# A change to a kernel

A Trainium2 kernel in raw Bass. Each change is traced through the code before it is run; then its result is given, and at the end why.

## The inputs

From the reference program:

~~~python
D_MODEL = 1024
BATCH = 1
SEQ = 1024
DEPTH = 1
PLE_DIM = 256
HG_WIDTH = D_MODEL // 2
HG_KDIM = 128
HG_HEADS = HG_WIDTH // HG_KDIM
HG_VDIM = HG_WIDTH // HG_HEADS
HG_CHUNK = 64
FOX_WIDTH = D_MODEL // 2
FOX_HDIM = 64
FOX_HEADS = FOX_WIDTH // FOX_HDIM
FOX_BLOCK = 128
D_FF = 4 * D_MODEL
N_IN = 4 * HG_WIDTH + 3 * FOX_WIDTH + FOX_HEADS + 2 * D_MODEL
LN_EPS = 1e-5
RMS_EPS = 1e-6
DEEPNORM_ALPHA = (2.0 * DEPTH) ** 0.25
DEEPNORM_BETA = (8.0 * DEPTH) ** -0.25
kernel_name = "hybrid_hgrn2_fox_deepnorm_block"
_drawn_inputs = setup_inputs
def setup_inputs(seed: int = 0) -> dict:
    key = jax.random.key(seed)
    ks = jax.random.split(key, 20)
    f32 = jnp.float32
    nrm = lambda k, shape, s: jax.random.normal(k, shape, f32) * s
    beta = DEEPNORM_BETA
    return {
        "x": nrm(ks[0], (BATCH, SEQ, D_MODEL), 1.0),
        "p": nrm(ks[1], (DEPTH, BATCH, SEQ, PLE_DIM), 1.0),
        "ln0_g": 1.0 + nrm(ks[2], (D_MODEL,), 0.02),
        "ln0_b": nrm(ks[3], (D_MODEL,), 0.02),
        "w_in": nrm(ks[4], (DEPTH, D_MODEL, N_IN), D_MODEL ** -0.5),
        "hg_lb": nrm(ks[5], (DEPTH + 1, HG_WIDTH), 1.0),
        "hg_norm_g": 1.0 + nrm(ks[6], (DEPTH, HG_WIDTH), 0.02),
        "fox_fb": jnp.linspace(1.0, 4.0, FOX_HEADS, dtype=f32)[None, :] + nrm(ks[7], (DEPTH, FOX_HEADS), 0.1),
        "w_a": nrm(ks[8], (DEPTH, HG_WIDTH, D_MODEL), beta * HG_WIDTH ** -0.5),
        "w_b": nrm(ks[9], (DEPTH, FOX_WIDTH, D_MODEL), beta * FOX_WIDTH ** -0.5),
        "w_o": nrm(ks[10], (DEPTH, D_MODEL, D_MODEL), beta * D_MODEL ** -0.5),
        "ln1_g": 1.0 + nrm(ks[11], (DEPTH, D_MODEL), 0.02),
        "ln1_b": nrm(ks[12], (DEPTH, D_MODEL), 0.02),
        "w_ff1": nrm(ks[13], (DEPTH, D_MODEL, D_FF), beta * D_MODEL ** -0.5),
        "w_ff2": nrm(ks[14], (DEPTH, D_FF, D_MODEL), beta * D_FF ** -0.5),
        "w_pg": nrm(ks[15], (DEPTH, D_MODEL, D_MODEL), D_MODEL ** -0.5),
        "w_p": nrm(ks[16], (DEPTH, PLE_DIM, D_MODEL), beta * PLE_DIM ** -0.5),
        "ln2_g": 1.0 + nrm(ks[17], (DEPTH, D_MODEL), 0.02),
        "ln2_b": nrm(ks[18], (DEPTH, D_MODEL), 0.02),
    }
def setup_inputs(seed=0):
    import zlib
    import numpy as np
    out = dict(_drawn_inputs(seed))
    spreads = {}
    factors = {'ln0_g': 2.819,
     'ln0_b': 2.917,
     'hg_lb': 6.58,
     'hg_norm_g': 30.343,
     'ln1_g': 7.846,
     'ln1_b': 8.111,
     'ln2_g': 23.703,
     'ln2_b': 23.957,
     'fox_fb': 2.685,
     'w_pg': 3.901}
    for name, (base, spread) in spreads.items():
        noise = np.random.default_rng([zlib.crc32(name.encode()), seed]).standard_normal(out[name].shape)
        drawn = base * np.exp(spread * noise) if base else spread * noise
        out[name] = __import__('jax').numpy.asarray(drawn.astype(out[name].dtype))
    for name, factor in factors.items():
        out[name] = (out[name] * factor).astype(out[name].dtype)
    return out
~~~

## The kernel

This version passes the check below. Parts that the changes do not touch are left out, as marked.

~~~python
from contextlib import ExitStack
import numpy as np
import concourse.bass as bass
from concourse import mybir
F32 = mybir.dt.float32
F32R = mybir.dt.float32r
BF16 = mybir.dt.bfloat16
U8 = mybir.dt.uint8
ALU = mybir.AluOpType
ACT = mybir.ActivationFunctionType
P = 128
S = 1024
D = 1024
KD = D // P
TT = S // P
HALF = 512
HG = 512
NHG = 4
FX = 512
NFX = 8
NPAIR = 4
# ... lines 22 to 29 left out
C_FQ, C_FK, C_FV, C_FF = 2048, 2560, 3072, 3584
C_GA, C_GB = 3592, 4616
CHUNKS = []
def _plan():
    add = CHUNKS.append
# ... lines 35 to 40 left out
        add(("in", C_HQ + 128 * (n + 1)))
        add(("in", C_HF + 128 * (n + 1)))
# ... lines 43 to 56 stand in the diff
    for m in range(8):
        add(("ab", 128 * m))
    for _ in range(2):
# ... lines 60 to 65 left out
C_VFX = 20
# ... lines 67 to 72 left out
SPARE = 2
WHI, WLO = 3, 7
XHI, XLO = 11, 19
PG_X, PG_G0, PG_B0 = 27, 38, 39
# ... lines 77 to 85 stand in the diff
PG_MIX = 11
PG_R, PG_G1, PG_B1, PG_PTH, PG_PTL, PG_PRAW = (19, 20, 51), 21, 22, 23, 25, 19
# ... lines 88 to 90 left out
EARLY_SLOT = [(10, 4), (8, 5), (10, 4), (10, 4)]
# ... lines 92 to 95 left out
SLOT = {1: 11, 2: 12, 5: 8, 6: 5, 3: 9, 7: 21, 4: 22}
# ... lines 97 to 102 left out
FW_SLOT = [(0, 1), (2, 3), (11, 12), (8, 5), (9, 21), (22, 19)]
PG_RS = 31
# ... lines 105 to 111 stand in the diff
    LAST_IN[_c] = max([b for b in range(_c) if PARTS[b] == PARTS[_c]], default=None)
HI_BY_ACT = range(C_O + 4, C_O + 16)
HG_LEAD = 12
NPG, NPAIRS = 4, 20
# ... lines 116 to 123 left out
AT = {e: n for n, e in enumerate(SEQ)}
DONE = {e: 2 * NPG + n + 1 for n, e in enumerate(SEQ)}
# ... lines 126 to 161 left out
def block_kernel(nc, x, p, ln0_g, ln0_b, w_in, hg_lb, hg_norm_g, fox_fb, w_a, w_b, w_o, ln1_g, ln1_b,
                 w_ff1, w_ff2, w_pg, w_p, ln2_g, ln2_b, c_ident, c_causal, c_masks,
                 h_scratch, c_scratch, pw_scratch, acc_scratch, act_scratch, out):
    with ExitStack() as ctx:
        sb = lambda name, shape, dt: ctx.enter_context(nc.sbuf_tensor(name, shape, dt))
        sem = lambda name: ctx.enter_context(nc.semaphore(name))
# ... lines 168 to 179 left out
        def F(page, off=0, n=1024):
            t, at = f32_pages[page + off // 1024]
            return t[:, at + off % 1024:at + off % 1024 + n]
        def R(page, off=0, n=1024):
            t, at = f32r_pages[page]
            return t[:, at + off:at + off + n]
        ident = sb("ident", [P, P], F32)
# ... lines 187 to 203 left out
        nmx = sb("nmx", [P, 2, 1], F32)
        psm = sb("psm", [P, 4, 1], F32)
        rinv = sb("rinv", [P, 2, 1], F32)
        dense = [ctx.enter_context(nc.psum_tensor(f"dense{i}", [P, 2 * HALF], F32)) for i in range(2)]
        mixA = ctx.enter_context(nc.psum_tensor("mixA", [P, 2 * HALF], F32))
        mixB = ctx.enter_context(nc.psum_tensor("mixB", [P, 2 * HALF], F32))
# ... lines 210 to 217 left out
        w_hi, w_hi_act, w_split = sem("w_hi"), sem("w_hi_act"), sem("w_split")
        mm_done = sem("mm_done")
# ... lines 220 to 223 left out
        v_ready = sem("v_ready")
# ... lines 225 to 227 left out
        eb_exp, qe_ready = sem("eb_exp"), sem("qe_ready")
        kd_sub, kd_exp, kd_ready, kt_turned, kt_done = (
            sem("kd_sub"), sem("kd_exp"), sem("kd_ready"), sem("kt_turned"), sem("kt_done"))
# ... lines 231 to 234 left out
        fq_ready, fk_ready = sem("fq_ready"), sem("fk_ready")
        c_lin, c_abs, c_log, c_ready, c_stored = (
            sem("c_lin"), sem("c_abs"), sem("c_log"), sem("c_ready"), sem("c_stored"))
        negc_in = [sem("negc_in0"), sem("negc_in1")]
        qk_done, x_ready, nmx_ready, p_ready, p_turned, pt_done, pv_done, o_ready = (
# ... lines 240 to 246 stand in the diff
        mix_ready = sem("mix_ready")
        pe_in, pe_turned, pe_hi, pe_split = sem("pe_in"), sem("pe_turned"), sem("pe_hi"), sem("pe_split")
# ... lines 249 to 269 left out
        fw_in, acc_in, AFTER_X = x_in[0:6], x_in[6:8], 16
        early_in, fr_in, AFTER_W0, AFTER_EARLY = w0_landed, w0_landed, 32, 64
# ... lines 272 to 277 stand in the diff
            SET.append((1 - SET[-1] if SET else 0) if on is None else on)
            BANK.append(0)
            earlier = [j for j in range(len(FREED)) if SET[j] == SET[-1]]
            BEFORE.append(earlier[-1] if earlier else None)
            for c in range(chunk - 3, chunk + 1) if name[0] in ("vhg", "vfx") else (chunk,):
                USED_BY[c] = len(FREED)
            FREED.append(freed)
            CHUNK_OF.append(chunk)
        for t in range(TT):
            job(("vhg", t), C_VHG + 3, (v_ready, t + 1))
        job(("f", 0), 4, (f_exp, 1))
        job(("q", 0), 5, (q_ready, 1))
        for n in range(NHG):
            c = 6 + 3 * n
            job(("g", n), c, (gate_ready, n + 1))
            if n < NHG - 1:
                job(("q", n + 1), c + 1, (q_ready, n + 2))
# ... lines 295 to 308 stand in the diff
            job(("B", m), C_AB + m, (b_used, m + 1))
        for h in range(2):
            for m in range(KD):
                job(("mix", h, m), C_O + 8 * h + m, (mix_ready, 8 * h + m + 1))
        for m in range(KD):
            job(("pw", m), C_PW + m // 4, (pw_ready, m + 1))
# ... lines 315 to 321 stand in the diff
        w_views = {"in": kview(w_in), "o": kview(w_o), "pg": kview(w_pg), "p": kview(w_p),
                   "ff1": kview(w_ff1), "ff2": kview(w_ff2), "a": kview(w_a), "b": kview(w_b)}
# ... lines 324 to 329 stand in the diff
            v = F(page, off, HALF).rearrange("q (a n) -> q a n", n=2 * m)
            return v[:, :, 0:m], v[:, :, m:2 * m], v[:, :, m - 1:m]
# ... lines 332 to 340 left out
        def x_part(i, k, lo):
# ... lines 342 to 347 left out
        def slot_half(q, i, lo, view_=None):
# ... lines 349 to 365 left out
        def _(sp):
            def load_chunk(c):
                kind, at = CHUNKS[c][0], CHUNKS[c][-1]
# ... lines 369 to 378 left out
                for dst, s in zip(k4, src):
                    if len(s.shape) == 3:
                        dst = dst.rearrange("q (k n) -> q k n", k=s.shape[1])
                    sp.dma_start(dst, s).then_inc(landed, 16)
            def load_negc(hh):
                if hh >= 2:
                    sp.wait_ge(x_ready, 8 * (hh - 1))
                sp.dma_start(F(PG_NEGC[hh % 2]), row(c_scratch[hh, :])).then_inc(negc_in[hh % 2], 16)
            sp.dma_start(F(PG_X), x_t[0]).then_inc(x_in[0], 16)
            for c in range(C_END):
# ... lines 389 to 392 left out
                if c == 5:
                    sp.dma_start(F(PG_T3, 0, P), c_causal).then_inc(consts_in, 16)
                    sp.dma_start(F(PG_T2), c_masks.rearrange("q a n -> q (a n)")).then_inc(consts_in, 16)
                    with nc.allow_non_contiguous_dma(reason="a few hundred words, once"):
# ... lines 397 to 399 left out
                        sp.dma_start(fb[0:NFX, :], fox_fb.rearrange("a h -> h a")).then_inc(cols_in, 16)
                if c == 25:
                    sp.wait_ge(c_ready, 1)
                    sp.dma_start(c_scratch[:, :], F(PG_CROW)[0:NFX, :]).then_inc(c_stored, 16)
# ... lines 404 to 411 stand in the diff
                                 p.rearrange("l a (t q) d -> q (l a t) d", q=P)).then_inc(pe_in, 16)
                    sp.dma_start(F(PG_G1), row(ln1_g[0, :])).then_inc(rows1_in, 16)
# ... lines 414 to 428 left out
            def load_pair(q):
                w, at = (w_views["pg"], 256 * q) if q < NPG else (w_views["ff1"], 256 * (q - NPG))
# ... lines 431 to 435 left out
                for i in range(2):
                    sp.dma_start(as4(F(PG_RW[q % 2] + i)), w[:, 4 * i:4 * i + 4, at:at + 256]).then_inc(rw_in[q % 2], 16)
# ... lines 438 to 448 left out
            def block_of(h, d, m, k):
                at = 256 * d + P * (m - 1)
# ... lines 451 to 510 left out
            last = NPAIRS - 1
# ... lines 512 to 549 left out
        def _(pool):
            for j in (2, 3):
# ... lines 552 to 559 stand in the diff
                elif LAST_IN[c] is not None:
                    pool.wait_ge(mm_done, USED_BY[LAST_IN[c]] + 1)
                elif c == 19:
                    pool.wait_ge(kt_turned, 2 * NHG)
                    pool.wait_ge(y_done, 2 * (NHG - 1))
                elif c == 24:
                    pool.wait_ge(o_done, 2 * NHG)
                if c not in HI_BY_ACT:
                    nc.gpsimd.tensor_copy(R(hi), F(RAW + c % 2)).then_inc(w_hi, 1)
                    pool.wait_ge(w_hi, c - 3 if c < HI_BY_ACT[0] else c - 3 - len(HI_BY_ACT))
                for at in (0, HALF):
                    ins = nc.gpsimd.tensor_tensor(R(lo, at, HALF), F(RAW + c % 2, at, HALF),
                                                  R(hi, at, HALF).bitcast(F32), ALU.subtract)
                ins.then_inc(w_split, 1)
            PT = nc.gpsimd.tensor_tensor
            for t in range(4, TT - 1):
                tt = slice((t - 4) * P, (t - 3) * P)
                pool.wait_ge(t_sum, 3 * (t - 4) + 2)
                PT(tr_all[:, 12:16, tt], x_raw[:, 4:8, tt], tr_all[:, 4:8, tt], ALU.subtract).then_inc(t4_sum, 1)
                for k in range(0, 16, 4):
                    pool.wait_ge(t_hi, t - 3 if t < 6 else 2 + k // 4 + 1)
                    PT(t_lo_all[:, k:k + 4, tt], tr_all[:, k:k + 4, tt], t_hi_all[:, k:k + 4, tt].bitcast(F32),
                       ALU.subtract).then_inc(t_split, 1)
# ... lines 583 to 591 left out
            def weight_sum(q, i):
                pool.wait_ge(rw_in[q % 2], 32 * (q // 2 + 1))
                slot_free(q, i)
                raw = lambda j: as4(F(SLOT[j], HALF, HALF))
# ... lines 596 to 631 left out
            for n, r in enumerate(BY_ACT):
                o = F(PG_OUT + r % 4)
                pool.wait_ge(ln2_z, n + 1)
                for at in (0, HALF):
                    cols = slice(at, at + HALF)
# ... lines 637 to 639 left out
                for at in (0, HALF):
                    cols = slice(at, at + HALF)
# ... lines 642 to 644 left out
        def _(pe):
            mm = nc.tensor.matmul
# ... lines 647 to 665 left out
            def feature_job(name, col, stride, acts_hi, acts_lo, ready=None, cut=halves):
                j = JOB[name]
                begin(j)
                hi, lo = PARTS[CHUNK_OF[j]]
# ... lines 670 to 672 left out
                for k in range(K):
                    if ready is not None:
                        pe.wait_ge(ready[0], ready[1](k))
                    at = col + k * stride
# ... lines 677 to 699 left out
            for t in range(TT + 1):
                if t < TT:
                    dst = (mixA, mixB)[t % 2]
# ... lines 703 to 714 left out
            def hg_step(n, i):
# ... lines 716 to 742 left out
                elif i < 20:
# ... lines 744 to 746 left out
                    pe.wait_ge(v_ready, TT)
# ... lines 748 to 751 left out
                elif i < 22:
                    hf = i - 20
                    pe.wait_ge(st_ready, 2 * n + hf + 1)
                    pe.wait_ge(qe_ready, n + 1)
                    pe.wait_ge(pred_done, 16 * n + 16)
                    for c in range(4 * hf, 4 * hf + 4):
                        o = bankM[2 + hf][:, (c % 4) * P:(c % 4 + 1) * P]
                        ins = mm(o, vtile(PG_VHG, c)[:, n * P:(n + 1) * P], F(PG_S, c * P, P),
                                 start=True, stop=c == 0)
                        if c:
                            ins = mm(o, F(PG_ST, c * P, P), F(PG_T1, c * P, P), start=False, stop=True)
                    ins.then_inc(o_done, 1)
                else:
                    hf = i - 22
                    pe.wait_ge(sq_done, 2 * n + hf + 1)
                    mm(bankM[hf], mean_w[:, :], F(PG_T3, hf * HALF, HALF), start=True,
                       stop=True).then_inc(rms_done, 1)
            def dense_stream(names):
# ... lines 770 to 776 stand in the diff
                    hg_step(*divmod(step - HG_LEAD, 24))
            for _ in stream:
                pass
# ... lines 780 to 841 stand in the diff
                for name, hi, lo, first in (("A", PG_YAH, PG_YAL, 0), ("B", PG_YBH, PG_YBL, 4)):
                    for _ in feature_job((name, m), first * P, P, [R(hi + k) for k in range(4)],
                                         [R(lo + k) for k in range(4)],
                                         (y_split, lambda k: first + k + 1) if m == 0 else None):
# ... lines 846 to 852 stand in the diff
                                                  F(PG_PRAW + t // 4, (t % 4) * PLE + k * P, P), ident[:, :])
                    ins.then_inc(pe_turned, 1)
            def turn_mix(t):
# ... lines 856 to 860 left out
                for k in range(KD):
                    ins = nc.tensor.transpose(mixA[:, k * P:(k + 1) * P], F(PG_MIX + k, t * P, P), ident[:, :])
# ... lines 863 to 892 left out
            def seven(o, page, i):
                for k in range(4):
                    hi, lo = R(page, k * P, P), R(page, HALF + k * P, P)
# ... lines 896 to 946 left out
            def down(w, cols):
# ... lines 948 to 957 left out
                for j in range(8):
# ... lines 959 to 965 left out
                    hi, lo = R(slot[0], j * P, P), R(slot[1], j * P, P)
# ... lines 967 to 991 left out
        def _(act):
            A = nc.scalar.activation
# ... lines 994 to 1011 left out
            def store_values(page, name, t, count):
                done(act, name, t)
                nc.scalar.copy(vtile(page, t), out_of(name, t)[:, 0:HG]).then_inc(v_ready, 1)
# ... lines 1015 to 1028 left out
            def neg_exp(page, sem_, *name):
                done(act, *name)
                A(F(page), out_of(*name)[:, :], ACT.Exp, scale=-1.0).then_inc(sem_, 1)
# ... lines 1032 to 1053 left out
            def scaled_copy(page, sem_, scale, *name):
                done(act, *name)
                nc.scalar.mul(F(page), out_of(*name)[:, :], scale).then_inc(sem_, 1)
            act.wait_ge(lb_mx, 1)
            A(lbt[:, 2:4, :], lbt[:, 0:2, :], ACT.Exp).then_inc(lb_exp, 1)
# ... lines 1059 to 1071 left out
            for n in range(NHG):
                nxt = n + 1
                q_page, b_page = PG_HQ + nxt % 2, PG_HB + nxt % 2
                for hl in range(14):
                    act.wait_ge(ab_sub, 14 * n + hl + 1)
                    ab = F(PG_AB + (hl % 4) // 2, (hl % 2) * HALF, HALF)
                    A(ab, ab, ACT.Exp).then_inc(ab_exp, 1)
                    if hl < 2:
                        act.wait_ge(kt_turned, 2 * n + hl + 1)
                        nc.scalar.copy(F(PG_KT, hl * HALF, HALF), bankM[hl]).then_inc(kt_done, 1)
                    elif hl == 2:
# ... lines 1083 to 1089 stand in the diff
                        sig_exp(q_page, "q", nxt)
                    elif hl == 5:
# ... lines 1092 to 1105 left out
                else:
                    scaled_copy(PG_FK, fk_ready, 1.0, "fk", 0)
                for hf in range(2):
                    act.wait_ge(o_done, 2 * n + hf + 1)
                    A(F(PG_T3, hf * HALF, HALF), bankM[2 + hf], ACT.Square).then_inc(sq_done, 1)
                if nxt < NHG:
# ... lines 1112 to 1115 left out
                for hf in range(2):
                    t3 = F(PG_T3, hf * HALF, HALF)
                    act.wait_ge(rms_done, 2 * n + hf + 1)
                    own_step(A(t3, bankM[hf], ACT.Ln, bias=eps[:, 1:2]))
# ... lines 1120 to 1161 stand in the diff
            for i in range(3, 15):
                sigmoid(G_PAGES[i], gx_exp, "gx", i)
            done(act, "gx", 15)
# ... lines 1165 to 1172 stand in the diff
            nc.scalar.preload_act_table_set("natural_log_exp_and_others")
            def pe_parts():
                for k in range(2):
                    act.wait_ge(pe_turned, k + 1)
                    nc.scalar.copy(R(PG_PTH + k), (mixA, mixB)[k][:, :]).then_inc(pe_hi, 1)
            def h1_high(t):
                cols = slice(t * P, (t + 1) * P)
                mixed = mixB[:, :].rearrange("q (k n) -> q k n", k=KD)
                act.wait_ge(h1_turned, t + 1)
                nc.scalar.copy(x_raw[:, :, cols], mixed).then_inc(h1_raw, 1)
                if t < 4:
                    nc.scalar.copy(b_hi[:, :, cols], mixed).then_inc(h1_hi, 1)
                else:
                    act.wait_ge(h1_raw, t + 1)
                    nc.scalar.copy(b22_hi_all[:, :, (t - 4) * P:(t - 3) * P], x_raw[:, 4:8, cols]).then_inc(b22_hi, 1)
            def t_high(t):
# ... lines 1189 to 1191 left out
                nc.scalar.copy(t_hi_all[:, :, tt], tr_all[:, :, tt]).then_inc(t_hi, 1)
            for h in range(2):
                for m in range(KD):
                    done(act, "mix", h, m)
                    nc.scalar.copy(F(PG_MIX + m, h * HALF, HALF),
                                   out_of("mix", h, m)[:, 0:HALF]).then_inc(mix_ready, 1)
                    c = C_O + 8 * h + m + 4
                    if c in HI_BY_ACT:
                        act.wait_ge(w_landed[c % 2], 32 * (c // 2 - 1))
                        nc.scalar.copy(R(PARTS[c][0]), F(RAW + c % 2)).then_inc(w_hi_act, 1)
# ... lines 1202 to 1272 left out
            for t in (6, 7):
                for n in range(4):
# ... lines 1275 to 1278 left out
                    cols = slice((t - 4) * P, (t - 3) * P)
# ... lines 1280 to 1310 left out
            last = NPAIRS - 1
# ... lines 1312 to 1360 left out
            for r in range(TT):
# ... lines 1362 to 1367 left out
                A(F(PG_OUT + r % 4), dense[r % 2][:, :], ACT.Identity, scale=rstd[:, r % 2, 2:3],
                  bias=rstd[:, r % 2, 1:2]).then_inc(ln2_z, 1)
        @block.vector
        def _(dve):
# ... lines 1372 to 1401 left out
            def low_part(lo_all, hi_all, src, t):
                cols = slice(t * P, (t + 1) * P)
# ... lines 1404 to 1468 left out
            def level_sub(n, hl):
                m, hf = 64 >> (hl // 2), hl % 2
                early, late, mid = level_views(PG_HB + n % 2, hf * HALF, m)
                to_early, to_late, _ = level_views(PG_AB + (hl % 4) // 2, (hl % 2) * HALF, m)
# ... lines 1473 to 1477 left out
            def level_mul(n, hl):
                m, hf = 64 >> (hl // 2), hl % 2
                early, late, _ = level_views(PG_AB + (hl % 4) // 2, (hl % 2) * HALF, m)
# ... lines 1481 to 1491 left out
            def states(n, u):
                dve.wait_ge(upd_done, 2 * n + u + 1)
                last = min(4 * u + 4, TT - 1) - 1
# ... lines 1495 to 1516 left out
            for n in range(NHG):
                for i in range(19):
# ... lines 1519 to 1526 left out
                    if i == 5:
                        dve.wait_ge(eb_exp, n + 1)
                        V.tensor_tensor(F(PG_T1), F(PG_T1), F(PG_HQ + n % 2), ALU.mult).then_inc(qe_ready, 1)
# ... lines 1530 to 1537 left out
                if n < NHG - 1:
# ... lines 1539 to 1542 left out
            z, tmp = F(PG_CROW)[0:NFX, :], F(PG_XP)[0:NFX, :]
            done(dve, "crow")
            V.tensor_scalar(z, out_of("crow")[0:NFX, :], fb[0:NFX, :], None, ALU.add).then_inc(c_lin, 1)
            dve.wait_ge(c_lin, 1)
            V.scalar_tensor_tensor(out=tmp, in0=z, scalar=-1.0, in1=z, op0=ALU.mult, op1=ALU.max).then_inc(c_abs, 1)
            dve.wait_ge(c_log, 1)
            then(V.scalar_tensor_tensor(out=z, in0=z, scalar=0.0, in1=tmp, op0=ALU.min, op1=ALU.subtract))
# ... lines 1550 to 1556 stand in the diff
                    if G % 8 == 0:
                        dve.wait_ge(negc_in[hh % 2], 16 * (hh // 2 + 1))
                    if G == 0:
                        dve.wait_ge(c_ready, 1)
                    if G >= 2:
                        dve.wait_ge(p_turned, G - 1)
                    V.tensor_tensor_reduce(out=F(PG_XP + G % 2, 0, L), in0=mixA[:, 0:L],
                                           in1=F(PG_NEGC[hh % 2], 0, L), scale=1.0, scalar=-3.0e38,
                                           op0=ALU.add, op1=ALU.max,
# ... lines 1566 to 1585 stand in the diff
            for m in range(KD + 1):
                if m < KD:
# ... lines 1588 to 1590 left out
                    done(dve, "A", m)
                    V.tensor_tensor(t1, out_of("A", m)[:, :], F(PG_GA[m]), ALU.mult).then_inc(a_used, 1)
                    done(dve, "B", m)
                    V.tensor_tensor(t2, out_of("B", m)[:, :], F(PG_GB[m]), ALU.mult).then_inc(b_used, 1)
                    dve.wait_ge(b_used, m + 1)
                    V.tensor_tensor(t1, t1, t2, ALU.add).then_inc(m_sum, 1)
                if m >= 1:
                    i = m - 1
                    dve.wait_ge(y_hi, 8 + i + 1)
                    V.tensor_tensor(R(PG_GB[i]), F(PG_M1 + 2 * (i % 2)), R(PG_GA[i]).bitcast(F32),
                                    ALU.subtract).then_inc(m_split, 1)
            for k in range(2):
                dve.wait_ge(pe_hi, k + 1)
                V.tensor_tensor(R(PG_PTL + k), (mixA, mixB)[k][:, :], R(PG_PTH + k).bitcast(F32),
                                ALU.subtract).then_inc(pe_split, 1)
            def h1_low(t):
                mixed = mixB[:, :].rearrange("q (k n) -> q k n", k=KD)
                cols = slice(t * P, (t + 1) * P)
                dve.wait_ge(h1_hi, t + 1)
                V.tensor_tensor(b_lo[:, :, cols], mixed, b_hi[:, :, cols].bitcast(F32), ALU.subtract).then_inc(h1_split, 1)
            def token_sums(t):
                mixed = mixB[:, :].rearrange("q (k n) -> q k n", k=KD)
                cols, tt = slice(t * P, (t + 1) * P), slice((t - 4) * P, (t - 3) * P)
# ... lines 1614 to 1634 left out
            def early_low(e, i):
                hi, lo = R(EARLY_SLOT[e][i - 1], 0, HALF), R(EARLY_SLOT[e][i - 1], HALF, HALF)
# ... lines 1637 to 1677 left out
            def add_up(q, c):
                m, cols = 2 * q + c // 10 - 1, slice((c % 10 - 1) * HALF, (c % 10) * HALF)
# ... lines 1680 to 1699 left out
            def fw_low(w):
                h, i, d = FW[w]
                hi, lo = FW_SLOT[w % 6]
# ... lines 1703 to 1710 left out
            for n, (q, i) in enumerate(SEQ):
                if q < NPG:
                    dve.wait_ge(early_out, 2 * NPG)
                    p1, u5, u2 = half(PG_P1E, q), half(PG_U, 1), half(PG_U, 0)
                    dst = lambda c: pg_half(q, c)
                else:
                    p1, u5, u2 = half(PG_P1, q % 2), half(PG_U5, q % 2), half(PG_U2, q % 2)
                    dst = lambda c: sq_half(q, c)
# ... lines 1719 to 1836 left out
            def last_add(half_, d):
                n = LAST4 + 4 * half_ + d
                cols = slice(half_ * 256, half_ * 256 + 256)
# ... lines 1840 to 1905 left out
~~~

## The check

Each version is built for the chip and then run in the instruction-level simulator with its race detector on. The run must end, and the outputs must be finite and agree with the reference within bounds. A version can fail by a data race, a semaphore race, a deadlock, NaN or inf, wrong values, a read of memory that it has not written, or a refusal by the build. The simulator fills memory that was never written with NaN and refuses most reads of bytes that still belong to an earlier tile.

## Change 1, to the kernel above

~~~diff
--- before.py
+++ after.py
@@ -43,14 +43,15 @@
     add(("in", C_HGATE + 384))
     add(("in", C_FQ))
     add(("in", C_FK))
-    add(("in", C_GA))
+    add(("in", C_FQ + 128))
     add(("in", C_FF))
     for j in range(4):
         add(("in", C_FV + 128 * j))
     for n in range(1, 4):
-        add(("in", C_FQ + 128 * n))
         add(("in", C_FK + 128 * n))
-    for m in range(1, 8):
+        if n < 3:
+            add(("in", C_FQ + 128 * (n + 1)))
+    for m in range(8):
         add(("in", C_GA + 128 * m))
     for m in range(8):
         add(("in", C_GB + 128 * m))
@@ -77,9 +78,11 @@
 PG_HQ, PG_HB, PG_HK, PG_GATE = 27, 29, 31, (33, SPARE)
 PG_AB, PG_S, PG_KT, PG_ST, PG_T1, PG_T2, PG_T3 = 34, 36, 37, 38, 39, 40, 41
 PG_VHG, PG_YA = 42, 46
-PG_FQ, PG_FK, PG_CROW, PG_NEGC = 27, 29, 32, (33, 41)
-PG_VFX, PG_XP, PG_PT, PG_O, PG_YB = 34, 38, (40, 32), SPARE, 42
-PG_GA = [31, 27, 29, 32, 28, 30, 33, 34]
+PG_FQ, PG_FK, PG_CROW, PG_NEGC = (27, 31), 29, 32, (SPARE, 41)
+PG_VS, PG_XP, PG_YB = (28, 30, 34, 35, 36, 37, 40, 32), 38, (44, 45, 42, 43)
+PG_QS, PG_KS, PG_KL = (50, 51), (52, 53), 33
+PG_PTH2, PG_PTL2 = 5, 9
+PG_GA = [27, 29, 31, 28, 30, 32, 33, 34]
 PG_GB = [35, 36, 37, 38, 39, 40, 41, SPARE]
 PG_YAH, PG_YAL, PG_YBH, PG_YBL = 11, 15, 19, 23
 PG_M1, PG_M2 = 46, 47
@@ -105,7 +108,8 @@
 FX_HI, FX_LO = (43, 27), (47, 35)
 PG_G2, PG_B2, PG_OUT = 13, 14, 15
 PG_W0 = 42
-BESIDE = {4: (46, 47), 5: (48, 49), 19: (33, 40), 24: (42, 43), 25: (44, 45)}
+BESIDE = {4: (46, 47), 5: (48, 49), 19: (33, 40), 24: (42, 43),
+          26: (3, 7), 27: (4, 8), 30: (3, 7), 31: (4, 8)}
 PARTS, LAST_IN = {}, {}
 for _c in range(len(CHUNKS)):
     PARTS[_c] = BESIDE.get(_c, (WHI + _c % 4, WLO + _c % 4))
@@ -240,7 +244,7 @@
             sem("qk_done"), sem("x_ready"), sem("nmx_ready"), sem("p_ready"), sem("p_turned"), sem("pt_done"),
             sem("pv_done"), sem("o_ready"))
         rinv_ready = sem("rinv_ready")
-        ot_done, yb_done = sem("ot_done"), sem("yb_done")
+        pt_split, o_moved = sem("pt_split"), sem("o_moved")
         gx_exp, gx_ready = sem("gx_exp"), sem("gx_ready")
         y_hi, y_split = sem("y_hi"), sem("y_split")
         a_used, b_used, m_sum, m_split = sem("a_used"), sem("b_used"), sem("m_sum"), sem("m_split")
@@ -272,6 +276,7 @@
         fx_in, AFTER_NEGC = negc_in, 64
         rows2_in, AFTER_ROWS = rows_in, 32
         out_stored, AFTER_PW = pw_stored + pw_in, 64
+        qk_hi, qk_lo, v_split, p_scaled = kd_sub, kd_exp, eb_exp, qe_ready
         JOB, FREED, CHUNK_OF, USED_BY, SET, BANK, BEFORE = {}, [], [], {}, [], [], []
         def job(name, chunk, freed, on=None):
             JOB[name] = len(FREED)
@@ -295,14 +300,15 @@
                 job(("f", n + 1), c + 2, (f_exp, n + 2))
         job(("fq", 0), 16, (fq_ready, 1))
         job(("fk", 0), 17, (fk_ready, 1))
-        job(("gx", 0), 18, (gx_exp, 1))
+        job(("fq", 1), 18, (fq_ready, 2))
         job(("crow",), 19, (c_lin, 1))
         for t in range(TT):
-            job(("vfx", t), C_VFX + 3, (v_ready, TT + t + 1))
+            job(("vfx", t), C_VFX + 3, (v_split, NHG + t + 1))
         for n in range(1, NPAIR):
-            job(("fq", n), 22 + 2 * n, (fq_ready, n + 1), on=0)
-            job(("fk", n), 23 + 2 * n, (fk_ready, n + 1), on=0)
-        for i in range(1, 16):
+            job(("fk", n), 22 + 2 * n, (fk_ready, n + 1), on=0)
+            if n + 1 < NPAIR:
+                job(("fq", n + 1), 23 + 2 * n, (fq_ready, n + 2), on=0)
+        for i in range(16):
             job(("gx", i), 29 + i, (gx_exp, i + 1), on=0 if i <= 3 else None)
         for m in range(KD):
             job(("A", m), C_AB + m, (a_used, m + 1))
@@ -315,7 +321,7 @@
         def out_of(*name):
             return dense[SET[JOB[name]]]
         def o_bank(G):
-            return dense[1][:, (G % 2) * HALF:(G % 2) * HALF + 64]
+            return dense[1][:, (G % 2) * HALF:(G % 2) * HALF + 2 * P]
         def done(eng, *name):
             eng.wait_ge(mm_done, JOB[name] + 1)
         kview = lambda w: w.rearrange("a (k p) n -> p (a k) n", p=P)
@@ -324,6 +330,15 @@
         ff2_rows = w_ff2.rearrange("a (j k p) n -> p k (a j) n", k=2, p=P)
         x_t = x.rearrange("a (t p) d -> (a t) p d", p=P)
         out_t = out.rearrange("a (t p) d -> (a t) p d", p=P)
+        def qk_rows(e):
+            return slice(64 * e, 64 * e + 64), slice(64 - 64 * e, 128 - 64 * e)
+        def v_part(t, lo, view_):
+            v = view_(PG_VS[t]).rearrange("q (n c f) -> q n c f", n=NPAIR, c=4)
+            return v[:, :, 1:3, :] if lo else v[:, :, 0::3, :]
+        def pt_part(G, lo):
+            i = G % 8
+            v = R(PG_PTL2 if lo else PG_PTH2, 0, 2048).rearrange("q (j n) -> q j n", n=2 * P)
+            return v[:, 0:i + 1, (i % 2) * P:(i % 2) * P + P]
         def vtile(page, t):
             return F(page + t // 2, (t % 2) * HG, HG)
         def level_views(page, off, m):
@@ -404,8 +419,8 @@
                     sp.wait_ge(c_stored, 16)
                     load_negc(0)
                     load_negc(1)
-                if 29 <= c < 35:
-                    load_negc(c - 27)
+                if 28 <= c < 34:
+                    load_negc(c - 26)
                 if c == C_O + 4:
                     done(sp, "B", KD - 1)
                     sp.dma_start(F(PG_PRAW, 0, 2048).rearrange("q (t d) -> q t d", d=PLE),
@@ -552,8 +567,29 @@
                 pool.wait_ge(w0_hi, j + 1)
                 nc.gpsimd.tensor_tensor(R(WLO + j), F(PG_W0 + j), R(WHI + j).bitcast(F32),
                                         ALU.subtract).then_inc(w0_split, 1)
+            def split_head(hh, done_):
+                n, e = hh // 2, hh % 2
+                own, other = qk_rows(e)
+                pool.wait_ge(qk_hi, NHG + 3 * hh + 3)
+                if hh == 0:
+                    pool.wait_ge(mm_done, JOB["crow",] + 1)
+                pool.wait_ge(w_split, done_)
+                for k, (dst, raw, hi) in enumerate((
+                        (R(PG_QS[e])[other, :], F(PG_FQ[n % 2])[own, :], R(PG_QS[e])[own, :]),
+                        (R(PG_KL)[own, :], F(PG_FK)[own, :], R(PG_KS[e])[own, :]))):
+                    if k:
+                        pool.wait_ge(qk_lo, NHG + 2 * hh + 1)
+                    for at in (0, HALF):
+                        cols = slice(at, at + HALF)
+                        ins = nc.gpsimd.tensor_tensor(dst[:, cols], raw[:, cols], hi[:, cols].bitcast(F32), ALU.subtract)
+                    ins.then_inc(qk_lo, 1)
+                pool.wait_ge(qk_lo, NHG + 2 * hh + 2)
             for c in range(4, C_END):
                 hi, lo = PARTS[c]
+                for hh in {25: (0, 1), 27: (2, 3), 28: (4,), 29: (5,), 30: (6,), 31: (7,)}.get(c, ()):
+                    split_head(hh, c - 4)
+                if c == 34:
+                    pool.wait_ge(pv_done, 8 * NPAIR)
                 pool.wait_ge(w_landed[c % 2], 32 * (c // 2 - 1))
                 if c in HI_BY_ACT:
                     pool.wait_ge(w_hi_act, HI_BY_ACT.index(c) + 1)
@@ -770,7 +806,7 @@
                 for name in names:
                     yield from std(name)
             stream = dense_stream([("g", 0), ("q", 1), ("f", 1), ("g", 1), ("q", 2), ("f", 2), ("g", 2),
-                                   ("q", 3), ("f", 3), ("g", 3), ("fq", 0), ("fk", 0), ("gx", 0), ("crow",)])
+                                   ("q", 3), ("f", 3), ("g", 3), ("fq", 0), ("fk", 0), ("fq", 1), ("crow",)])
             for step in range(HG_LEAD + 24 * NHG):
                 next(stream)
                 if step >= HG_LEAD:
@@ -780,62 +816,54 @@
             for t in range(TT):
                 value_job("vfx", t)
             def scores(G):
-                n, e, i = G // 16, (G // 8) % 2, G % 8
-                lo = 64 * e
-                pe.wait_ge(fk_ready, n + 1)
-                pe.wait_ge(fq_ready, n + 1)
+                hh, i = G // 8, G % 8
+                e = hh % 2
+                own = qk_rows(e)[0]
+                pe.wait_ge(qk_hi, NHG + 3 * hh + 3)
+                pe.wait_ge(qk_lo, NHG + 2 * hh + 2)
                 if G:
                     pe.wait_ge(x_ready, G)
                 else:
                     pe.wait_ge(y_done, 2 * NHG)
-                if G >= 18:
-                    pe.wait_ge(yb_done, (G - 18) // 16 + 1)
-                q = F(PG_FQ + n % 2, i * P, P)[lo:lo + 64, :]
-                k = F(PG_FK + n % 2)[lo:lo + 64, :]
                 L = (i + 1) * P
-                if L > HALF:
-                    mm(mixA[:, 0:HALF], q, k[:, 0:HALF], start=True, stop=True)
-                at = HALF if L > HALF else 0
-                mm(mixA[:, at:L], q, k[:, at:L], start=True, stop=False)
+                for at in range(0, L, HALF):
+                    cols = slice(at, max(at + 2 * P, min(L, at + HALF)))
+                    last = L <= at + HALF
+                    mm(mixA[:, cols], R(PG_QS[e], i * P, P), R(PG_KS[e])[:, cols], start=True, stop=False)
+                    mm(mixA[:, cols], R(PG_QS[e], i * P, P)[own, :], R(PG_KL)[own, cols], start=False, stop=not last)
                 mm(mixA[:, L - P:L], identb[:, :], causal[:, :], start=False, stop=True,
                    ).then_inc(qk_done, 1)
             def turn_probs(G):
                 i = G % 8
-                pe.wait_ge(p_ready, G + 1)
+                pe.wait_ge(p_scaled, NHG + G + 1)
                 if G:
-                    pe.wait_ge(pt_done, G)
+                    pe.wait_ge(pt_split, G)
                 for j in range(i + 1):
                     ins = nc.tensor.transpose(mixB[:, j * P:(j + 1) * P], F(PG_XP + G % 2, j * P, P), ident[:, :])
                 ins.then_inc(p_turned, 1)
-            def weigh_values(G):
-                i, hh = G % 8, G // 8
-                pe.wait_ge(pt_done, G + 1)
-                if G >= 2:
-                    pe.wait_ge(o_ready, G - 1)
-                for j in range(i + 1):
-                    ins = mm(o_bank(G), F(PG_PT[G % 2], j * P, P),
-                             vtile(PG_VFX, j)[:, 64 * hh:64 * hh + 64], start=j == 0, stop=j == i)
+            def weigh_values(m):
+                hh, last = m // 4, 2 * (m % 4) + 1
+                pe.wait_ge(pt_split, 2 * m + 2)
+                if m >= 2:
+                    pe.wait_ge(o_ready, m - 1)
+                for j in range(last + 1):
+                    v = R(PG_VS[j], hh * P, P)
+                    mm(o_bank(m), v, R(PG_PTH2 + j // 4, (j % 4) * 2 * P, 2 * P), start=j == 0, stop=False)
+                    ins = mm(o_bank(m), v, R(PG_PTL2 + j // 4, (j % 4) * 2 * P, 2 * P), start=False, stop=j == last)
                 ins.then_inc(pv_done, 1)
-            def turn_outputs(n):
-                pe.wait_ge(o_ready, 16 * (n + 1))
-                pe.wait_ge(x_ready, min(16 * (n + 1) + 2, 64))
-                for i in range(TT):
-                    ins = nc.tensor.transpose(mixA[:, i * P:(i + 1) * P], F(PG_O, i * P, P), ident[:, :])
-                ins.then_inc(ot_done, 1)
-            pe.wait_ge(v_ready, 2 * TT)
-            stream = dense_stream([(x, n) for n in range(1, NPAIR) for x in ("fq", "fk")]
-                                  + [("gx", i) for i in range(1, 16)])
-            next(stream)
+            pe.wait_ge(v_split, NHG + TT)
+            stream = dense_stream([("fk", 1), ("fq", 2), ("fk", 2), ("fq", 3), ("fk", 3)] + [("gx", i) for i in range(16)])
             for G in range(16 * NPAIR + 3):
-                if G >= 18 and (G - 18) % 16 == 0:
-                    turn_outputs((G - 18) // 16)
+                if G >= 4 and G % 2 == 0:
+                    weigh_values((G - 4) // 2)
+                if 2 <= G < 66:
+                    turn_probs(G - 2)
                 if G < 64:
                     scores(G)
-                if 1 <= G < 65:
-                    turn_probs(G - 1)
-                if 2 <= G < 66:
-                    weigh_values(G - 2)
                 next(stream)
+            for _ in range(5):
+                next(stream)
+            pe.wait_ge(o_ready, 8 * NPAIR)
             for _ in stream:
                 pass
             for m in range(KD):
@@ -846,7 +874,7 @@
                         pass
             def turn_embeddings():
                 pe.wait_ge(pe_in, 16)
-                pe.wait_ge(yb_done, NPAIR)
+                pe.wait_ge(pt_split, 16 * NPAIR)
                 for k in range(2):
                     for t in range(TT):
                         ins = nc.tensor.transpose((mixA, mixB)[k][:, t * P:(t + 1) * P],
@@ -1083,7 +1111,7 @@
                         eb_part(n)
                     elif n == NHG - 1:
                         if hl == 8:
-                            scaled_copy(PG_FQ, fq_ready, 0.125, "fq", 0)
+                            scaled_copy(PG_FQ[0], fq_ready, 0.125, "fq", 0)
                     elif hl == 4:
                         if n:
                             act.wait_ge(y_done, 2 * n)
@@ -1120,42 +1148,73 @@
                     A(t3, t3, ACT.Exp, scale=-0.5).then_inc(rs_ready, 1)
                 if nxt < NHG:
                     sig_end(PG_GATE[nxt % 2], g_exp)
-            neg_exp(PG_GA[0], gx_exp, "gx", 0)
+            scaled_copy(PG_FQ[1], fq_ready, 0.125, "fq", 1)
+            def head_high(hh, k):
+                n, e = hh // 2, hh % 2
+                own, other = qk_rows(e)
+                act.wait_ge(fq_ready, n + 1)
+                act.wait_ge(fk_ready, n + 1)
+                if hh >= 2:
+                    act.wait_ge(qk_done, 8 * (hh - 1))
+                raw = F(PG_FK)[own, :] if k else F(PG_FQ[n % 2])[own, :]
+                dst = R(PG_QS[e])[own, :] if k == 0 else R(PG_KS[e])[own if k == 1 else other, :]
+                nc.scalar.copy(dst, raw).then_inc(qk_hi, 1)
+            for k in range(3):
+                head_high(0, k)
             tmp = F(PG_XP)[0:NFX, :]
             act.wait_ge(c_abs, 1)
             own_step(A(tmp, tmp, ACT.Exp, scale=-1.0))
             A(tmp, tmp, ACT.Ln, bias=1.0).then_inc(c_log, 1)
             for t in range(TT):
-                store_values(PG_VFX, "vfx", t, 8)
+                done(act, "vfx", t)
+                if t == TT - 1:
+                    act.wait_ge(c_stored, 16)
+                nc.scalar.copy(v_part(t, False, R), out_of("vfx", t)[:, 0:HG].rearrange(
+                    "q (n c f) -> q n c f", n=NPAIR, c=2)).then_inc(v_ready, 1)
+                if t < 3:
+                    head_high(1, t)
+            def stream_out(k):
+                if k >= 5:
+                    act.wait_ge(qk_lo, NHG + 2 * (6 if k == 5 else 8))
+                    neg_exp(G_PAGES[k - 5], gx_exp, "gx", k - 5)
+                elif k % 2 == 0:
+                    n = k // 2 + 1
+                    act.wait_ge(qk_lo, NHG + 4 * n)
+                    scaled_copy(PG_FK, fk_ready, 1.0, "fk", n)
+                else:
+                    n = k // 2 + 2
+                    act.wait_ge(qk_lo, NHG + 4 * (n - 1))
+                    scaled_copy(PG_FQ[n % 2], fq_ready, 0.125, "fq", n)
             G_PAGES = PG_GA + PG_GB
-            act.wait_ge(c_stored, 16)
-            for G in range(16 * NPAIR + 3):
-                if G % 8 == 7 and G < 64:
-                    k = G // 8
-                    n = k // 2 + 1
-                    if k >= 6:
-                        neg_exp(G_PAGES[k - 5], gx_exp, "gx", k - 5)
-                    elif k % 2 == 0:
-                        scaled_copy(PG_FQ + n % 2, fq_ready, 0.125, "fq", n)
-                    else:
-                        scaled_copy(PG_FK + n % 2, fk_ready, 1.0, "fk", n)
-                if G >= 18 and (G - 18) % 16 == 0:
-                    n = (G - 18) // 16
-                    act.wait_ge(ot_done, n + 1)
-                    nc.scalar.copy(F(PG_YB + n), mixA[:, :]).then_inc(yb_done, 1)
-                if G < 64:
-                    L = (G % 8 + 1) * P
-                    act.wait_ge(nmx_ready, G + 1)
-                    x_ = F(PG_XP + G % 2, 0, L)
-                    if G >= 4:
-                        act.wait_ge(rinv_ready, G - 3)
-                    A(x_, x_, ACT.Exp, bias=nmx[:, G % 2, :], accum_out=psm[:, G % 4, :]).then_inc(p_ready, 1)
+            for G in range(16 * NPAIR + 4):
                 if 1 <= G < 65:
-                    L = ((G - 1) % 8 + 1) * P
-                    act.wait_ge(p_turned, G)
-                    if G >= 3:
-                        act.wait_ge(pv_done, G - 2)
-                    nc.scalar.copy(F(PG_PT[(G - 1) % 2], 0, L), mixB[:, 0:L]).then_inc(pt_done, 1)
+                    g = G - 1
+                    act.wait_ge(nmx_ready, g + 1)
+                    x_ = F(PG_XP + g % 2, 0, (g % 8 + 1) * P)
+                    if g >= 4:
+                        act.wait_ge(rinv_ready, g - 3)
+                    A(x_, x_, ACT.Exp, bias=nmx[:, g % 2, :], accum_out=psm[:, g % 4, :]).then_inc(p_ready, 1)
+                if G and G % 8 == 0 and G <= 64:
+                    stream_out(G // 8 - 1)
+                if 2 <= G < 66:
+                    g = G - 2
+                    act.wait_ge(p_turned, g + 1)
+                    if g >= 2:
+                        act.wait_ge(pv_done, g // 2)
+                    nc.scalar.copy(pt_part(g, False), mixB[:, 0:(g % 8 + 1) * P].rearrange("q (j n) -> q j n", n=P),
+                                   ).then_inc(pt_done, 1)
+                if 1 <= G < 65:
+                    g = G - 1
+                    x_ = F(PG_XP + g % 2, 0, (g % 8 + 1) * P)
+                    act.wait_ge(rinv_ready, g + 1)
+                    A(x_, x_, ACT.Identity, scale=rinv[:, g % 2, :]).then_inc(p_scaled, 1)
+                if G >= 4 and G % 2 == 0:
+                    m = (G - 4) // 2
+                    own, other = qk_rows(m // 4 % 2)
+                    act.wait_ge(pv_done, m + 1)
+                    nc.scalar.copy(F(PG_YB[m // 8], (m % 4) * 2 * P, 2 * P)[own, :], o_bank(m)[other, :]).then_inc(o_moved, 1)
+                if G >= 8 and G % 8 < 3 and G // 8 + 1 < NFX:
+                    head_high(G // 8 + 1, G % 8)
             for i in range(3):
                 sig_log(G_PAGES[i])
                 sig_end(G_PAGES[i], gx_ready)
@@ -1165,8 +1224,9 @@
             for k in range(4):
                 nc.scalar.copy(R(PG_YAH + k), F(PG_YA + k)).then_inc(y_hi, 1)
             sigmoid(G_PAGES[15], gx_exp, "gx", 15)
+            act.wait_ge(o_ready, 8 * NPAIR)
             for k in range(4):
-                nc.scalar.copy(R(PG_YBH + k), F(PG_YB + k)).then_inc(y_hi, 1)
+                nc.scalar.copy(R(PG_YBH + k), F(PG_YB[k])).then_inc(y_hi, 1)
             for m in range(KD):
                 act.wait_ge(m_sum, m + 1)
                 nc.scalar.copy(R(PG_GA[m]), F(PG_M1 + 2 * (m % 2))).then_inc(y_hi, 1)
@@ -1550,7 +1610,28 @@
             then(V.memset(tmp, 1.0))
             then(V.tensor_tensor_scan(tmp, tmp, z, 0.0, ALU.mult, ALU.add))
             V.tensor_scalar(z, tmp, -1.0, None, ALU.mult).then_inc(c_ready, 1)
-            for G in range(16 * NPAIR + 2):
+            for t in range(TT):
+                dve.wait_ge(v_ready, TT + t + 1)
+                V.tensor_tensor(v_part(t, True, R), out_of("vfx", t)[:, 0:HG].rearrange("q (n c f) -> q n c f", n=NPAIR, c=2),
+                                v_part(t, False, R).bitcast(F32), ALU.subtract).then_inc(v_split, 1)
+            blocks = R(PG_PTH2, 0, 6 * 1024).rearrange("q (j n) -> q j n", n=2 * P)
+            for G in range(16 * NPAIR + 4):
+                if 1 <= G < 65:
+                    g = G - 1
+                    dve.wait_ge(p_ready, g + 1)
+                    if g >= 2:
+                        dve.wait_ge(p_scaled, NHG + g - 1)
+                    V.reciprocal(rinv[:, g % 2, :], psm[:, g % 4, :]).then_inc(rinv_ready, 1)
+                if 2 <= G < 66:
+                    g = G - 2
+                    L = (g % 8 + 1) * P
+                    if g >= 2:
+                        dve.wait_ge(pv_done, g // 2)
+                    if g % 2 == 0:
+                        V.memset(blocks[:, g % 8 + 1::16, 0:P].bitcast(F32), 0.0)
+                    dve.wait_ge(pt_done, g + 1)
+                    V.tensor_tensor(pt_part(g, True), mixB[:, 0:L].rearrange("q (j n) -> q j n", n=P),
+                                    pt_part(g, False).bitcast(F32), ALU.subtract).then_inc(pt_split, 1)
                 if G < 64:
                     hh, L = G // 8, (G % 8 + 1) * P
                     dve.wait_ge(qk_done, G + 1)
@@ -1566,20 +1647,16 @@
                                            accum_out=mx[:, G % 2, :]).then_inc(x_ready, 1)
                     dve.wait_ge(x_ready, G + 1)
                     V.tensor_scalar(nmx[:, G % 2, :], mx[:, G % 2, :], -1.0, None, ALU.mult).then_inc(nmx_ready, 1)
-                if G >= 2:
-                    g, n, e, i = G - 2, (G - 2) // 16, ((G - 2) // 8) % 2, (G - 2) % 8
-                    dve.wait_ge(p_ready, g + 1)
-                    V.reciprocal(rinv[:, g % 2, :], psm[:, g % 4, :]).then_inc(rinv_ready, 1)
-                    dve.wait_ge(rinv_ready, g + 1)
-                    dve.wait_ge(pv_done, g + 1)
-                    if g % 16 == 0 and n:
-                        dve.wait_ge(ot_done, n)
-                    V.tensor_scalar(F(PG_O, i * P + 64 * e, 64), o_bank(g), rinv[:, g % 2, :], None,
-                                    ALU.mult).then_inc(o_ready, 1)
+                if G >= 5 and G % 2 == 1:
+                    m = (G - 5) // 2
+                    own = qk_rows(m // 4 % 2)[0]
+                    yb = F(PG_YB[m // 8], (m % 4) * 2 * P, 2 * P)[own, :]
+                    dve.wait_ge(o_moved, m + 1)
+                    V.tensor_tensor(yb, o_bank(m)[own, :], yb, ALU.add).then_inc(o_ready, 1)
             for k in range(8):
                 dve.wait_ge(y_hi, k + 1)
                 src, hi, lo = ((F(PG_YA + k), PG_YAH + k, PG_YAL + k) if k < 4
-                               else (F(PG_YB + k - 4), PG_YBH + k - 4, PG_YBL + k - 4))
+                               else (F(PG_YB[k - 4]), PG_YBH + k - 4, PG_YBL + k - 4))
                 V.tensor_tensor(R(lo), src, R(hi).bitcast(F32), ALU.subtract).then_inc(y_split, 1)
             dve.wait_ge(gx_ready, 3)
             dve.wait_ge(gx_exp, 16)
~~~

### Trace

1. Hunks in order.
- `_plan`: chunks 18 and 24 to 29 are reordered.
- Pages: `PG_FQ`, `PG_NEGC`, `PG_VS`, `PG_YB`, `PG_QS`, `PG_KS`, `PG_KL`, `PG_PTH2`, `PG_PTL2` and `PG_GA` change.
- `BESIDE`: chunk 25 leaves; 26, 27, 30 and 31 enter.
- Semaphores: `pt_split` and `o_moved` are new; four aliases reuse `kd_sub`, `kd_exp`, `eb_exp` and `qe_ready`.
- Jobs and views: new job order, 256-column `o_bank`, `v_part`, `pt_part`.
- SP: `load_negc` runs at chunks 28 to 33.
- Pool: `split_head`, plus a wait at c=34.
- PE: f32r scores and paired value products; `turn_outputs` is removed.
- ACT and DVE: new attention loops, per-head splits and output sums.

2. Chunk numbers. 16 to 19 are FQ0, FK0, FQ1, FF; 20 to 23 are FV; then 24 FK1, 25 FQ2, 26 FK2, 27 FQ3, 28 FK3, and 29 to 36 GA. The jobs use 22+2n = 24, 26, 28 for `fk`, 23+2n = 25, 27 for `fq`, and 29+i for `gx`. The old total from 24 to 36 was also 13, so later chunks keep their numbers.

3. Do weight parts overlap the probability pages 5, 6, 9 and 10? Chunks 22 and 23 use them and end with the last `vfx`. ACT has waited for every `vfx` before its first `pt_part`. Chunks 24 to 33 use (42,43), then (4,8) and (3,7) alternately. Chunk 34 returns to (5,9) behind `pool.wait_ge(pv_done, 8 * NPAIR)`, which is 32. `LAST_IN` gives 25→21, 26→20, 27→25, 28→26 and so on up to 33→31. No overlap remains.

4. Score operands. For e=0, `QS` holds q high in rows 0–63 and q low in 64–127, while `KS` holds k high in both halves. The full product is qh·kh + ql·kh, and the half-row product with `PG_KL` adds qh·kl. For L=128 the columns are 0:256, for L=640 the second slice is 512:768, and for L=1024 it is 512:1024. All are written k columns within one bank, and DVE reads only 0:L. `head_high` waits `qk_done, 8 * (hh - 1)`, so head hh-2 has released its copies and, through `qk_hi`, Pool is ordered too. `PG_KL` is page 33, chunk 19's high part; the wait for `crow` closes that reuse.

5. Value operands. `v_part` puts an even head as hi|lo and an odd head as lo|hi. Own rows of the output therefore carry the high part and the other rows the low part. ACT copies the other half into `PG_YB`, and DVE adds own rows, both SBUF and PSUM inputs starting at the same partition. Head m//4 and tokens (m%4)·256 land in the page for n=m//8.

6. Are all 256 probability columns written? At m=0, block 0 gets columns 0:128 from g=0 and 128:256 from g=1. Block 1 gets its first half from the memset at index 1 and its second from g=1; the low copy is index 17, which is page 9 block 1. At g%8=6 the indices are 7 and 23, the last blocks of pages 6 and 10. Overwriting waits `pv_done, g // 2`: for g=2 that is 1, for g=62 it is 31. The memset precedes the DVE write that raises `pt_split`, on a strict FIFO queue.

7. Can the attention loops block each other? At iteration G, ACT's exp needs DVE iteration G-1. DVE's reciprocal needs that exp, and ACT's Identity needs that reciprocal. PE's transpose of G-2 needs ACT's Identity from iteration G-1. PE's `weigh_values` needs `pt_split` = G-2, raised by DVE iteration G-1. ACT's copy of G-2 needs that transpose, then DVE subtracts. `scores(G)` needs `x_ready` G from the preceding DVE iteration. The final outputs are PE at G=66, ACT at G=66, DVE at G=67, all m=31. The chain is acyclic.

8. Projection supply. Stream steps 0–7 are fk1, 8–15 fq2, 16–23 fk2, 24–31 fq3, 32–39 fk3, 40–47 gx0. ACT at G=8 stores fk1 before head 2 and before the set is needed. Chunk 27 waits for head 3, whose high part is issued by ACT G=18; the stream needs 27 at step 24. Chunk 28 waits for head 4 at G=26 and is needed at 32. Chunk 29 waits for head 5 at G=34 and is needed at 40. Chunks 30 and 31 wait for G=42 and G=50, needed at 48 and 56. Page releases `qk_lo` NHG+4, +8, +12, +16 occur before their stream outputs. No supply cycle appears.

9. Negc supply. SP's c=28 needs chunk 26 freed, which happens before heads 2 and 3, so hh=2 can load before G=16. Loads 3 to 7 depend at most on head splits at G=18, 26, 34, 42 and 50, against needs at 24, 32, 40, 48 and 56. `PG_NEGC[0]` now takes the last gate page; `c_ready` on DVE follows its recurrent work. The exact SP statement before these loads is left out, but either placement leaves this progression.

10. In-place softmax hazards. Identity after Exp on ACT is ordered through `p_ready` → `rinv_ready`. Reuse of rinv waits `p_scaled, NHG + g - 1`, and psm has four slots guarded by `rinv_ready, g - 3`. DVE reuses XP after `p_turned, G - 1`. mixB is passed PE → ACT → DVE → PE by `p_turned`, `pt_done`, `pt_split`. `o_bank` m and m+1 are different banks, and reuse waits `o_ready, m - 1`. The PSUM skill page makes bank overlap between engines an error; these handoffs prevent it.

11. Aliased semaphores begin at NHG and their new producers follow the recurrent stage; `eb_exp` and `qe_ready` visibly reach 4. The increment lines for `kd_sub` and `kd_exp` are left out, so their base is unproved. So is the allocation behind pages 50–53 and the contiguous view of pages 5–10.

12. The tail. Stream calls are 67+5=72, ending gx3, all in set 0. Set 1 is reused only after `o_ready` 32. ACT writes pages 28, 30 and later gate pages after `pv_done` 32, `YB` is read after `o_ready` 32, and `turn_embeddings` waits `pt_split` 64.

13. Pool writes low q to the opposite 64 partitions. Its two inputs start together; the Trainium skill does not say that output must start there too. This and the f32 memset beneath an f32r matmul are residual build risks.

14. No printed line yields a failure. The riskiest access is the paired probability tile with its zeroed half-block, closed by `pt_split, 2 * m + 2` and `pv_done, g // 2`. The forecast is a pass.

Verdict before the run: it passes the check (chance of passing: 80 in 100).

### Result

The version passed the check. It also gave the right result on a Trainium2 chip.

## Why change 1 passed

A near version failed with a data race:

~~~text
RaceCondition: Serialization hazard (Pool instruction with Q7 core 4 writing SBUF partitions 64-79 then Pool instruction with Q7 core 0 writing SBUF partitions 64-79): the earlier instruction is Pool instruction #70 and engine Pool is only synchronized with Pool instructions through #68 when the current instruction issues; two Q7 cores both reading, or both writing, the same 16 SBUF partitions at the same time can corrupt data and hang the Pool engine (seen on trn2 hardware). Make the Pool engine wait for the earlier instruction's completion before it issues the current one.
Earlier instruction:
[cut]
~~~

From that version to this one (the hunks that bear on the fault; 2 others are left out):

~~~diff
--- before.py
+++ after.py
@@ -568,5 +568,5 @@
                 nc.gpsimd.tensor_tensor(R(WLO + j), F(PG_W0 + j), R(WHI + j).bitcast(F32),
                                         ALU.subtract).then_inc(w0_split, 1)
-            def split_head(hh):
+            def split_head(hh, done_):
                 n, e = hh // 2, hh % 2
                 own, other = qk_rows(e)
@@ -574,14 +574,19 @@
                 if hh == 0:
                     pool.wait_ge(mm_done, JOB["crow",] + 1)
-                for dst, raw, hi in ((R(PG_QS[e])[other, :], F(PG_FQ[n % 2])[own, :], R(PG_QS[e])[own, :]),
-                                     (R(PG_KL)[own, :], F(PG_FK)[own, :], R(PG_KS[e])[own, :])):
+                pool.wait_ge(w_split, done_)
+                for k, (dst, raw, hi) in enumerate((
+                        (R(PG_QS[e])[other, :], F(PG_FQ[n % 2])[own, :], R(PG_QS[e])[own, :]),
+                        (R(PG_KL)[own, :], F(PG_FK)[own, :], R(PG_KS[e])[own, :]))):
+                    if k:
+                        pool.wait_ge(qk_lo, NHG + 2 * hh + 1)
                     for at in (0, HALF):
                         cols = slice(at, at + HALF)
                         ins = nc.gpsimd.tensor_tensor(dst[:, cols], raw[:, cols], hi[:, cols].bitcast(F32), ALU.subtract)
                     ins.then_inc(qk_lo, 1)
+                pool.wait_ge(qk_lo, NHG + 2 * hh + 2)
             for c in range(4, C_END):
                 hi, lo = PARTS[c]
                 for hh in {25: (0, 1), 27: (2, 3), 28: (4,), 29: (5,), 30: (6,), 31: (7,)}.get(c, ()):
-                    split_head(hh)
+                    split_head(hh, c - 4)
                 if c == 34:
                     pool.wait_ge(pv_done, 8 * NPAIR)
~~~

The easiest place to break is the Pool queue, where `split_head` puts 64-partition instructions between full-width weight splits. The Trainium skill's GPSIMD page says consecutive Pool instructions are not a barrier between cores. The message extends this to two cores both writing, or both reading, one group of 16 partitions.

Counted from the operand's start, a full-width subtraction writes partitions 64–79 with core 4. Head 0's first subtraction writes `R(PG_QS[e])[other, :]`, which starts at 64, so core 0 writes the same partitions. The destinations are different pages, but the hazard goes by partitions.

The message names Pool #70 and synchronization through #68. That fits chunk 24's copy, awaited by `w_hi`, followed by two unawaited subtractions; the pair is likely #70 and head 0's q subtraction.

`pool.wait_ge(w_split, done_)` closes it. At `c` = 25, `done_` is 21, the number of chunks from 4 to 24. `pool.wait_ge(qk_lo, NHG + 2 * hh + 2)` guards the return to full width, where core 4 takes over partitions that core 0 used. The wait under `if k` orders q before k. Neither of these was removed alone: not run.

The trace in hindsight. The forecast was right, but the trace never tested the risk that the near version exposed. Step 13 noticed "low q to the opposite 64 partitions" and asked only about operand legality. Step 4 used `qk_done` and `qk_hi` for data order and step 8 used `qk_lo` for page release; neither looked at order between Q7 cores.



Steps 9 and 11 marked left-out lines: the SP statement, the `kd_sub` and `kd_exp` increments and the page allocation. The pass settles these in the simulator, along with step 13's two build doubts; the separate chip run also gave the right result.

To carry over. When a change mixes full-width and half-width Pool instructions, count Q7 cores from each operand's start partition.
